# A change to a kernel

A Trainium2 kernel in raw Bass. Each change is traced through the code before it is run; then its result is given, and at the end why.

## The inputs

From the reference program:

~~~python
D_MODEL = 2048
BATCH = 1
SEQ = 256
DEPTH = 1
D_MIX = D_MODEL
D_POOL = D_MIX // 2
POOL_WINDOWS = (2, 4, 8, 16)
N_POOL_GROUPS = len(POOL_WINDOWS)
POOL_GROUP = D_POOL // N_POOL_GROUPS
D_ATTN = D_MIX - D_POOL
HEAD_DIM = 128
N_HEADS = D_ATTN // HEAD_DIM
IDX_HEADS = 16
IDX_DIM = 64
TOPK_MAX = 256
Q_BLOCK = 128
D_FF = 5632
CONV_WIDTH = 3
EPS = 1e-6
D_IN = D_POOL + 3 * D_ATTN + IDX_HEADS * IDX_DIM + IDX_DIM + IDX_HEADS
D_MIX_2 = D_MODEL
CONV_W = D_MIX_2 // 2
CONV_GROUPS = 16
GLA_HEADS = 4
GLA_DV = D_MIX_2 - CONV_W
HEAD_V = GLA_DV // GLA_HEADS
GLA_DK = GLA_DV // 2
HEAD_K = GLA_DK // GLA_HEADS
GATE_RANK = 16
GATE_TAU = 16
CHUNK = 64
CONV_K = 3
D_IN_2 = 3 * CONV_W + 2 * GLA_DK + 2 * GLA_DV + GATE_RANK
_drawn_inputs = setup_inputs
def setup_inputs(seed=0):
    out = dict(first_inputs(seed))
    for name, value in second_inputs(seed + 1).items():
        if name != "x":
            out[name + "_2"] = value
    return out
def setup_inputs(seed=0):
    import zlib
    import numpy as np
    out = dict(_drawn_inputs(seed))
    spreads = {}
    factors = {'pool_scale': 4.679,
     'q_norm_g': 8.0,
     'k_norm_g': 8.0,
     'ffn_norm_g': 4.056,
     'conv_b': 8.0,
     'b_mod_2': 4.57,
     'mix_pre_w_2': 13.27,
     'mix_post_w_2': 40.816,
     'gate_w2_2': 2.964,
     'gate_b_2': 200.0,
     'gla_norm_w_2': 200.0,
     'ffn_pre_w_2': 20.405,
     'ffn_post_w_2': 42.136}
    for name, (base, spread) in spreads.items():
        noise = np.random.default_rng([zlib.crc32(name.encode()), seed]).standard_normal(out[name].shape)
        drawn = base * np.exp(spread * noise) if base else spread * noise
        out[name] = jnp.asarray(drawn.astype(out[name].dtype))
    for name, factor in factors.items():
        out[name] = (out[name] * factor).astype(out[name].dtype)
    return out
~~~

## The kernel

This version passes the check below. Parts that the changes do not touch are left out, as marked.

~~~python
from contextlib import ExitStack
import numpy as np
import concourse.bass as bass
from concourse import mybir
F32 = mybir.dt.float32
F32R = mybir.dt.float32r
ALU = mybir.AluOpType
ACT = mybir.ActivationFunctionType
AX_X = mybir.AxisListType.X
P = 128
D = 2048
S = 256
TT = S // P
KT = D // P
F = 5632
FT = F // P
# ... lines 17 to 25 left out
GLA_DV = 256
# ... lines 27 to 31 left out
BLOCK = 512
KC = 4
CHUNK_EL = KC * BLOCK
HALF = CHUNK_EL // 2
RAW_SLOTS = 4
HL_SLOTS = 4
# ... lines 38 to 45 left out
C_N = C_INV + 64
A_ATTN, A_FFN, A_PSC, A_MPRE, A_FPRE, A_MPOST, A_GB, A_QG, A_KG, A_GLA, A_CW = 0, 16, 32, 40, 56, 72, 88, 92, 93, 94, 96
# ... lines 48 to 67 left out
        self.n0, self.m0, self.b0 = len(order), m0, block
# ... lines 69 to 71 left out
        self.pairs, self.rest, self.m0, self.n0, self.unit = [], None, None, None, None
# ... lines 73 to 94 left out
        ph.m0, ph.n0 = count["g"], len(order)
# ... lines 96 to 110 left out
ORDER, PH = plan()
# ... lines 112 to 120 left out
def two_blocks(nc, consts, x_in, xT_in, cols_in, rests, out, w):
    with ExitStack() as ctx:
# ... lines 123 to 125 left out
        def sem(name):
            if name not in sems:
                sems[name] = ctx.enter_context(nc.semaphore(name))
            return sems[name]
        raw = sb("raw", [P, RAW_SLOTS, CHUNK_EL])
        w_hi = sb("w_hi", [P, HL_SLOTS, HALF], F32R)
        w_lo = sb("w_lo", [P, HL_SLOTS, HALF], F32R)
        x = sb("x", [P, TT, D])
        a_hl = sb("a_hl", [P, KT, 2, S], F32R)
        con = sb("con", [P, C_N])
# ... lines 136 to 139 left out
        a_hi, a_lo = a_hl[:, :, 0, :], a_hl[:, :, 1, :]
# ... lines 141 to 144 left out
        ps = ctx.enter_context(nc.psum_tensor("ps", [P, 4096], F32))
        def reg(at, n):
            return region[:, at:at + n]
        def main(g):
            return ps[:, 1024 * g:1024 * (g + 1)]
        SIDE = 2048
        def side(b, n=512):
            return ps[:, SIDE + 512 * b:SIDE + 512 * b + n]
        def quad(g):
            return ps[:, 2048 * g:2048 * (g + 1)]
        def turn_bank(p, k):
            if p in (1, 3):
                return side(k % 4)
            n = (4, 5, 0, 1, 2, 3, 4, 5)[k]
            return side(n) if n < 4 else main(1)[:, 512 * (n - 4):512 * (n - 3)]
        def turned_there(p, k):
            return k - (4 if p in (1, 3) else 6)
        ident = con[:, C_ID:C_ID + P]
        ones = con[:, C_ONE:C_ONE + P]
        tri = con[:, C_TRI:C_TRI + P]
        def colA(r, n=1):
            return col[:, 0, r:r + n]
        def colB(r, n=1):
            return col[:, 1, r:r + n]
        def sm(at, n=1):
# ... lines 170 to 182 left out
        hn = reg(0, 4096).rearrange("p (t d) -> p t d", t=TT)
        xt = reg(4096, 4096).rearrange("p (k s) -> p k s", k=KT)
# ... lines 185 to 228 left out
        a_raw = region_r[:, 10240:18432].rearrange("p (k l s) -> p k l s", k=KT, l=2)
# ... lines 230 to 242 left out
        hi_ready = sem("hi_ready")
        lo_ready = sem("lo_ready")
        w_used = sem("w_used")
# ... lines 246 to 257 left out
        K_ORDER = {name: (0, 1, 2, 3) for name in RUNS}
# ... lines 259 to 281 left out
        def down_end(name):
            return 2 * (PH[name].m0 + FT)
        block = ctx.enter_context(nc.Block())
        @block.sync
        def _(sp):
            def slot_free(n, r=0, stride=16):
# ... lines 288 to 290 left out
                if kind == "g":
                    sp.wait_ge(lo_ready, 2 * (at + 1) + r * stride)
# ... lines 293 to 296 left out
            def load_columns(n, src):
                if n < 2:
                    dst = raw[:, n, :].rearrange("p (k n) -> p k n", k=KC)
                    src = src.rearrange("(k p) n -> p k n", p=P)
                    for kk in ((0, 1), (1, 2)) if n == 0 else ((0, 2),):
                        sp.dma_start(dst[:, slice(*kk), :], src[:, slice(*kk), :]).then_inc(sem(f"raw_part{n}{kk[0]}"), 16)
                        load_xT({(0, 1): 1, (1, 2): 2, (0, 2): 4}[kk])
                    sp.dma_start(dst[:, 2:4, :], src[:, 2:4, :]).then_inc(raw_full[n], 16)
# ... lines 305 to 310 left out
                if n == 3:
                    sp.dma_start(con[:, 0:C_LVL], consts[:, 0:C_LVL]).then_inc(sem("con_first"), 16)
            def load_xT(i):
                a, b = XT_PIECES[i]
                sp.dma_start(xt[:, a:b, :].rearrange("p k s -> p (k s)"), xT_in[:, KT + S * a:KT + S * b]).then_inc(sem(f"xt_loaded{i}"), 16)
# ... lines 316 to 361 left out
            def load_parameters():
                load_rest("in1")
                sp.dma_start(col.rearrange("p n r -> p (n r)"), cols_in).then_inc(sem("cols_loaded"), 16)
                sp.dma_start(con[:, C_LVL:C_N], consts[:, C_LVL:C_N]).then_inc(sem("con_rest"), 16)
                sp.dma_start(c_row[:], w["c_2"].rearrange("(o d) -> o d", o=1).partition_broadcast(P)).then_inc(sem("c_loaded"), 16)
            def load_pool():
                sp.wait_ge(w_used, 2 * (PH["in1"].rest + 1))
# ... lines 369 to 387 left out
        def _(act):
            seq = [0]
            def link(ins):
                seq[0] += 1
                ins.then_inc(sem("act_step"), 1)
                act.wait_ge(sem("act_step"), seq[0])
            def round_half(m, half, r=0, raw_add=0):
# ... lines 395 to 399 left out
                if hh >= HL_SLOTS:
                    act.wait_ge(w_used, hh - HL_SLOTS + 1 + r * 16)
                nc.scalar.activation(w_hi[:, hh % HL_SLOTS, :], raw[:, n % RAW_SLOTS, half * HALF:(half + 1) * HALF], ACT.Copy).then_inc(hi_ready, 1)
            def rest_rounds(name, cols):
                act.wait_ge(sem(f"rest_{name}"), 16)
                n_el = KT * cols // 2
                for half in range(2):
                    hh = 2 * PH[name].rest + half
                    act.wait_ge(w_used, hh - HL_SLOTS + 1)
                    nc.scalar.activation(w_hi[:, hh % HL_SLOTS, 0:n_el], REST[name][:, half * n_el:(half + 1) * n_el],
                                         ACT.Copy).then_inc(hi_ready, 1)
# ... lines 411 to 434 left out
            def low_out_halved(name, i0, blk, sub):
                sub = int(sub)
                pair, n = PH[name].pairs[i0], halved_before(name, i0, blk)
                act.wait_ge(w_used, 2 * (pair.m0 + 4 * blk + 2 * (sub + 1)))
                if n:
                    act.wait_ge(sem("halved_first"), n) if sub == 0 else act.wait_ge(epi_done, pair.b0 + blk)
                nc.scalar.activation(low_half_block(name, sub), main(sub).rearrange("p (f l s) -> p f l s", f=2, l=2)[:, :, 1, :],
                                     ACT.Copy).then_inc(sem("halved_low"), 1)
# ... lines 443 to 464 left out
            def normed_part(p, c):
                act.wait_ge(sem("rstd_ready"), 2 * p)
                cols = slice(BLOCK * c, BLOCK * (c + 1))
                nc.scalar.activation(hn[:, 1, cols], x[:, 1, cols], ACT.Copy, scale=sm(RSTD + 2 * p + 1)).then_inc(sem("hn_act"), 1)
            def fill_first(name):
# ... lines 470 to 473 left out
                rounded(0).then_inc(sem("hi_tile"), 1)
                act.wait_ge(sem("raw_part00"), 16)
                nc.scalar.activation(w_hi[:, 0, first], raw[:, 0, first], ACT.Copy).then_inc(sem("w_tile"), 1)
                act.wait_ge(sem("raw_part01"), 16)
                nc.scalar.activation(w_hi[:, 0, BLOCK:HALF], raw[:, 0, BLOCK:HALF], ACT.Copy).then_inc(hi_ready, 1)
# ... lines 479 to 481 left out
                for kk in range(2):
                    part = slice(BLOCK * kk, BLOCK * (kk + 1))
                    nc.scalar.activation(w_hi[:, 1, part], raw[:, 0, HALF + BLOCK * kk:HALF + BLOCK * (kk + 1)],
                                         ACT.Copy).then_inc(hi_ready if kk else sem("w_tile"), 1)
                    if kk == 0:
                        act.wait_ge(sem("xt_loaded2"), 16)
                    rounded(2 + kk).then_inc(act_hi if kk else sem("hi_tile"), 1)
# ... lines 489 to 501 left out
            def deviation_row():
                act.wait_ge(sem("sum_spread"), 1)
                nc.scalar.activation(rstd_row[0], side(3)[:, 0:S], ACT.Sqrt, bias=sm(EPS_AT), scale=1.0 / D).then_inc(sem("sd_row"), 1)
            def fill_up(k, gain):
                act.wait_ge(sem("turned"), k + 1)
                for kk in range(2):
                    kt = 2 * k + kk
                    nc.scalar.activation(xt_up[:, kt, :], side(k % 4)[:, S * kk:S * (kk + 1)], ACT.Copy,
                                         scale=gain[:, kt:kt + 1]).then_inc(sem("xt_up"), 1)
                act.wait_ge(sem("xt_up"), 2 * k + 2)
                nc.scalar.activation(a_raw_up[:, 2 * k:2 * k + 2, 0, :], xt_up[:, 2 * k:2 * k + 2, :], ACT.Copy).then_inc(act_hi, 1)
            def rstd_to_row():
                act.wait_ge(sem("rstd_spread"), 1)
                nc.scalar.activation(rstd_row[1], side(0)[:, 0:S], ACT.Copy).then_inc(sem("rstd_out"), 1)
            def scaled_hi(n, src, k):
                act.wait_ge(sem("xt_scaled"), 8 * n + k + 1)
                nc.scalar.activation(a_hi[:, 2 * k:2 * k + 2, :], src[:, 2 * k:2 * k + 2, :], ACT.Copy).then_inc(act_hi, 1)
            def norm(p, name, scale, shift=None):
                def evict(k):
                    act.wait_ge(sem("turned"), 8 * (p - 1) + k + 1)
                    for kk in range(2):
                        kt = 2 * k + kk
                        ins = nc.scalar.activation(xt[:, kt, :], turn_bank(p, k)[:, S * kk:S * (kk + 1)], ACT.Identity,
                                                   bias=shift[:, kt:kt + 1], scale=scale[:, kt:kt + 1])
                    ins.then_inc(sem("xt_act"), 1)
                    act.wait_ge(sem("xt_act"), 4 * (p - 2) + k // 2 + 1)
                normed_part(p, 1)
                for k in range(KT // 2):
                    if shift is None:
                        act.wait_ge(sem("turned"), 8 * (p - 1) + k + 1)
                        for kk in range(2):
                            kt = 2 * k + kk
# ... lines 534 to 542 stand in the diff
                        if k % 2:
                            evict(k)
                        else:
                            act.wait_ge(sem("xt_dve"), 5 * (p - 2) + k // 2 + 2)
                        ins = nc.scalar.activation(a_hi[:, 2 * k:2 * k + 2, :], xt[:, 2 * k:2 * k + 2, :], ACT.Copy)
                    ins.then_inc(act_hi, 1)
                    if 2 <= k <= 5:
                        lead(name, (k,))
                    if k == 2:
                        normed_part(p, 3)
            def split_mixed(src, kts):
                for k in kts:
                    at = 2 * (k % 4)
                    nc.scalar.activation(a_hi[:, 2 * k:2 * k + 2, :], src[:, at:at + 2, :], ACT.Copy).then_inc(act_hi, 1)
            def epi_z(ph, blk, i0, i, r):
                if ph is PH["in1"] and i0 == 0:
                    return
                act.wait_ge(w_used, block_end(ph, i0, blk) + 16 * r)
                act.wait_ge(epi_done, ph.pairs[i0].b0 + blk)
                nc.scalar.activation(z[:, bass.ds(2 * i + blk, 1), :].rearrange("p b n -> p (b n)"), main(blk), ACT.Copy).then_inc(epi_done, 1)
            def epi_none(ph, blk, i0, i, r):
                pass
            def low_out(q, ph, blk, i0, i, r):
                n = q * 22 + 2 * i0 + blk
                act.wait_ge(w_used, block_end(ph, i0, blk) + 16 * r)
                if n >= 2:
                    act.wait_ge(sem("up_summed"), n - 1 + 2 * r)
                nc.scalar.activation(up_low[blk], quad(blk).rearrange("p (f l s) -> p f l s", f=4, l=2)[:, :, 1, :],
                                     ACT.Copy).then_inc(sem("up_low"), 1)
            def last_tap(q, ph, blk, i0, i, r, tiles):
                layer = q + 1
                dst = (c_gate, c_val)[blk]
# ... lines 575 to 579 left out
                for f in tiles:
                    tap = col[:, last, bass.ds(4 * i + f + FT * blk, 1)]
                    bias = col[:, 3, bass.ds(4 * i + f + FT * blk, 1)] if layer == 1 else 0.0
                    nc.scalar.activation(dst[:, f, :], up_sum[blk][:, f, :], ACT.Identity, bias=bias,
                                         scale=tap).then_inc(sem("conv_first"), 1)
# ... lines 585 to 609 left out
            def down(name, q, up_name):
                ph, ended = PH[name], (PH[up_name], 1, 10, 10, 0)
                def split_g(j, kt):
                    nc.scalar.activation(a_hi[:, j % 4, :], g[:, bass.ds(kt, 1), :].rearrange("p f s -> p (f s)"),
                                         ACT.Copy).then_inc(sem("g_hi"), 1)
                act.wait_ge(w_used, 2 * (BEFORE_DOWN[name].m0 + 5))
# ... lines 616 to 628 left out
                with act.Fori(0, (FT - 4) // DOWN_BODY) as r:
                    for j in range(DOWN_BODY):
                        act.wait_ge(w_used, 2 * (ph.m0 + j + 1) + 16 * r)
# ... lines 632 to 643 left out
            def rectify(n):
                K = P * (n // 8 + 1)
# ... lines 646 to 650 left out
            def qk_out(n):
                dst, wcol = ((kT, colA(A_KG)), (qT, colA(A_QG)))[n // 4]
                b, t = divmod(n % 4, 2)
                act.wait_ge(sem("qk_turned"), n + 1)
                nc.scalar.activation(dst[:, 4 * b:4 * b + 4, t * P:(t + 1) * P], side(n % 4).rearrange("p (h s) -> p h s", h=4),
                                     ACT.Copy, scale=wcol).then_inc(sem("qkT_ready"), 1)
            def soft_exp(u):
# ... lines 658 to 660 left out
                nc.scalar.activation(s, s, ACT.Exp, scale=HD ** -0.5).then_inc(sem("p_exp"), 1)
            def probs_out(u):
                act.wait_ge(sem("p_turned"), u + 1)
                nc.scalar.activation(pT[u], side(u % 3), ACT.Copy).then_inc(sem("pT_ready"), 1)
            def attn_out(n):
                t, hg, b, _ = ATTEND[n]
                act.wait_ge(sem("pv_done"), n + 1)
                nc.scalar.activation(yT_attn[:, 4 * hg:4 * hg + 4, t * P:(t + 1) * P], side(b).rearrange("p (h s) -> p h s", h=4),
                                     ACT.Copy).then_inc(sem("yT_attn_ready"), 1)
            def pool_out(e):
                act.wait_ge(sem("pool_mixed"), e + 1)
                for f in (2 * e, 2 * e + 1):
                    nc.scalar.activation(yT_pool[:, f, :], pool_bank(e)[:, S * (f % 2):S * (f % 2 + 1)], ACT.Copy,
                                         scale=colA(A_PSC + f)).then_inc(sem("yT_pool_ready"), 1)
            def mixer1(at):
# ... lines 676 to 689 left out
                if at == 12:
                    act.wait_ge(sem("widx_turned"), 1)
                    nc.scalar.activation(sm(WIDX, TT * IDX_HEADS), side(2, TT * IDX_HEADS), ACT.Copy).then_inc(sem("widx_ready"), 1)
# ... lines 693 to 718 left out
            act.wait_ge(w_used, 2 * PH["out1"].m0)
# ... lines 720 to 787 left out
            def mixer2(at):
                if at == 7:
                    nc.scalar.activation(region_r[0:GATE_ROWS, 18432:18432 + 512 + S], con[0:GATE_ROWS, 0:512 + S], ACT.Copy,
                                         scale=0.0).then_inc(sem("stack_zero"), 1)
                if at == 8:
                    act.wait_ge(sem("gate_loaded"), 16)
                    act.wait_ge(sem("stack_zero"), 1)
                    for row in (0, 64):
                        nc.scalar.activation(w_stack[row:row + GATE_RANK, :], gate_w2, ACT.Copy).then_inc(sem("gate_hi"), 1)
                if at == 10:
                    act.wait_ge(w_used, 2 * (PH["in2"].rest + 1))
                    for row in (0, 32):
                        nc.scalar.activation(a_stack[row:row + GATE_RANK, :], side(0)[0:GATE_RANK, 0:S], ACT.Copy).then_inc(sem("alrT_hi"), 1)
                if at == 14:
                    act.wait_ge(sem("gate_mm"), 1)
                    for h in range(GLA_HEADS):
                        nc.scalar.activation(xg[:, h, :], ps[:, SIDE + S * h:SIDE + S * (h + 1)], ACT.Identity,
                                             bias=colA(A_GB + h)).then_inc(sem("xg_ready"), 1)
                if at == 17:
                    nc.scalar.activation(sm(E_LAST), ones[:, 0:1], ACT.Exp)
                if at == 15:
# ... lines 809 to 811 left out
                    nc.scalar.activation(ta, ta, ACT.Ln, bias=ones[:, 0:1]).then_inc(sem("ln_ready"), 1)
                if at >= 18 and at % 2 == 0 and (at - 18) // 2 < len(LEVELS):
                    act.wait_ge(sem("lvl_diff"), (at - 18) // 2 + 1)
                    link(nc.scalar.activation(reg(A1, 1024), reg(A1, 1024), ACT.Abs))
                    nc.scalar.activation(reg(A1, 1024), reg(A1, 1024), ACT.Exp, scale=-1.0).then_inc(sem("lvl_exp"), 1)
# ... lines 817 to 819 left out
                if at in (39, 43):
                    b = (at - 39) // 4
                    act.wait_ge(sem("ccx_ready"), b + 1)
                    for f in range(4 * b, 4 * b + 4):
                        nc.scalar.activation(cx[:, f, :], cc[:, f, :], ACT.Copy, scale=colA(A_CW + 16 + f)).then_inc(sem("mix_tap"), 1)
                if at == 39:
                    act.wait_ge(sem("o_done"), 1)
                    nc.scalar.activation(o_gla.rearrange("p t h e -> p (t h e)"), ps[:, SIDE:SIDE + 2048], ACT.Copy).then_inc(sem("o_out"), 1)
# ... lines 828 to 836 left out
                if at == 46:
                    act.wait_ge(sem("o_turned"), 1)
                    for f in range(8):
                        nc.scalar.activation(yT_gla[:, f, :], ps[:, SIDE + S * f:SIDE + S * (f + 1)], ACT.Copy,
                                             scale=colA(A_GLA + f % 2)).then_inc(sem("yT_gla_ready"), 1)
            pairs("in2", epi_z, GATE_RANK, mixer2)
            act.wait_ge(sem("yT_gla_ready"), 8)
            nc.scalar.activation(a_first[:, :, 0, :], yT_gla[:, 0:2, :], ACT.Copy).then_inc(act_hi, 1)
            lead("out2", range(3))
            last_epi("in2", epi_z)
            act.wait_ge(w_used, 2 * PH["out2"].m0)
# ... lines 848 to 852 left out
            def epi_sums(ph, blk, i0, i, r):
                act.wait_ge(w_used, block_end(ph, i0, blk))
                j = 2 * i0 + blk
                for t in range(TT):
                    square(main(blk)[:, BLOCK * t:BLOCK * (t + 1)], BLOCK * (2 * j + t), P_SS + 4 * t + j).then_inc(sem(f"post_sq{t}"), 1)
            pairs("out2", epi_sums)
            for t in range(TT):
                act.wait_ge(sem("out2_first"), 1) if t == 0 else act.wait_ge(w_used, 2 * PH["up2"].m0)
                square(main(1)[:, BLOCK * t:BLOCK * (t + 1)], BLOCK * (6 + t), LAST + 8 + t).then_inc(sem(f"post_sq{t}"), 1)
# ... lines 862 to 879 left out
            for t in range(TT):
                for n in range(4):
                    if t == 1 and n == 3:
                        act.wait_ge(w_used, down_end("down2"))
                    else:
                        act.wait_ge(sem("down2_bank"), 4 * t + n + 1)
                    at = D * t + BLOCK * n
                    square(ps[:, at:at + BLOCK], at, E_SS + 4 * t + n if n < 3 else LAST + 10 + t).then_inc(sem(f"end_sq{t}"), 1)
                post_deviation(2 + t)
        @block.vector
        def _(dve):
            v = nc.vector
            seq = [0]
            def link(ins):
                seq[0] += 1
                ins.then_inc(sem("dve_step"), 1)
                dve.wait_ge(sem("dve_step"), seq[0])
            def low_half(m, half, r=0):
                n, hh = RAW_OF[m], 2 * m + half
                dve.wait_ge(hi_ready, hh + 1 + r * 16)
                v.tensor_tensor(w_lo[:, hh % HL_SLOTS, :], raw[:, n % RAW_SLOTS, half * HALF:(half + 1) * HALF],
                                w_hi[:, hh % HL_SLOTS, :].bitcast(F32), ALU.subtract).then_inc(lo_ready, 1)
            def rest_lows(name, cols):
                n_el = KT * cols // 2
                for half in range(2):
                    hh = 2 * PH[name].rest + half
                    dve.wait_ge(hi_ready, hh + 1)
                    v.tensor_tensor(w_lo[:, hh % HL_SLOTS, 0:n_el], REST[name][:, half * n_el:(half + 1) * n_el],
                                    w_hi[:, hh % HL_SLOTS, 0:n_el].bitcast(F32), ALU.subtract).then_inc(lo_ready, 1)
# ... lines 909 to 949 left out
            def sum_halved(name, i0, blk, sub):
                dve.wait_ge(sem("halved_low"), 2 * halved_before(name, i0, blk) + sub + 1)
                v.tensor_tensor(z[:, 2 * i0 + blk, BLOCK * sub:BLOCK * (sub + 1)].rearrange("p (f s) -> p f s", f=2),
                                main(sub).rearrange("p (f l s) -> p f l s", f=2, l=2)[:, :, 0, :], low_half_block(name, sub),
                                ALU.add).then_inc(epi_done if sub else sem("halved_first"), 1)
            def last_epi(name, epi):
                i = RUNS[name][-1][1] - 1
                epi(PH[name], 1, i, i, 0)
# ... lines 958 to 964 left out
            def normed(p, t, cols):
                v.tensor_scalar(hn[:, t, cols], x[:, t, cols], sm(RSTD + 2 * p + t), None, ALU.mult).then_inc(sem("hn_dve"), 1)
            HALVES = (slice(0, D // 2), slice(D // 2, D))
            def normed_block(p, c):
                normed(p, 1, slice(BLOCK * c, BLOCK * (c + 1)))
            def norm(p, name, scale, shift=None):
                f = FILL[name]
# ... lines 972 to 979 stand in the diff
                    if shift is None:
                        for kk in range(2):
                            kt = 2 * k + kk
                            ins = v.scalar_tensor_tensor(out=a_lo[:, kt, :], in0=turn_bank(p, k)[:, S * kk:S * (kk + 1)],
                                                         scalar=scale[:, kt:kt + 1], in1=a_hi[:, kt, :].bitcast(F32),
                                                         op0=ALU.mult, op1=ALU.subtract)
                    else:
                        if k % 2 == 0:
                            dve.wait_ge(sem("xt_dve"), 5 * (p - 2) + k // 2 + 2)
                        ins = v.tensor_tensor(a_lo[:, 2 * k:2 * k + 2, :], xt[:, 2 * k:2 * k + 2, :],
                                              a_hi[:, 2 * k:2 * k + 2, :].bitcast(F32), ALU.subtract)
                    ins.then_inc(act_ready, 1)
                def evict(k):
                    dve.wait_ge(sem("turned"), 8 * (p - 1) + k + 1)
                    for kk in range(2):
                        kt = 2 * k + kk
                        ins = v.tensor_scalar(xt[:, kt, :], turn_bank(p, k)[:, S * kk:S * (kk + 1)], scale[:, kt:kt + 1],
                                              shift[:, kt:kt + 1], ALU.mult, ALU.add)
                        if k == 0 and kk == 0:
                            ins.then_inc(sem("xt_dve"), 1)
                    ins.then_inc(sem("xt_dve"), 1)
# ... lines 1001 to 1026 left out
            def epi_scaled(ph, blk, i0, i, r):
                if i0:
                    return
                dve.wait_ge(w_used, block_end(ph, i0, blk))
# ... lines 1031 to 1033 left out
            def epi_residual(ph, blk, i0, i, r):
                dve.wait_ge(w_used, block_end(ph, i0, blk))
                j = 2 * i0 + blk
                xs = x[:, :, BLOCK * j:BLOCK * (j + 1)]
                v.tensor_tensor(xs, main(blk).rearrange("p (t n) -> p t n", t=TT), xs, ALU.add).then_inc(epi_done, 1)
# ... lines 1039 to 1046 left out
            def tap(q, ph, blk, i0, i, r, j):
                row = ((4, 5), (7, 8))[q][j]
                shift = 2 - j
                dst = (c_gate, c_val)[blk]
                n = q * 22 + 2 * i0 + blk
                dve.wait_ge(sem("conv_first" if j else "conv_second"), 4 * n + 4 + 8 * r)
                for f in range(4):
                    ins = v.scalar_tensor_tensor(
                        out=dst[:, f, shift:], in0=up_sum[blk][:, f, 0:S - shift], scalar=col[:, row, bass.ds(4 * i + f + FT * blk, 1)],
                        in1=dst[:, f, shift:], op0=ALU.mult, op1=ALU.add)
                    if j:
                        ins.then_inc(sem("conv_second"), 1)
                    elif f == 3:
                        ins.then_inc(epi_done, 1)
# ... lines 1061 to 1091 left out
            def down(name, q, up_name):
                ph, up_ph = PH[name], PH[up_name]
                def split_g(j, kt, r):
                    dve.wait_ge(sem("g_hi"), FT * q + j + 1 + DOWN_BODY * r)
                    v.tensor_tensor(a_lo[:, j % 4, :], g[:, bass.ds(kt, 1), :].rearrange("p f s -> p (f s)"),
                                    a_hi[:, j % 4, :].bitcast(F32), ALU.subtract).then_inc(sem("g_split"), 1)
# ... lines 1098 to 1118 left out
            def fill_first(name):
# ... lines 1120 to 1123 left out
                for h in range(2):
                    at = HALF * h
                    if h == 0:
                        dve.wait_ge(sem("hi_tile"), 1)
                        remaining(0).then_inc(sem("first_ready"), 1)
                    dve.wait_ge(sem("w_tile"), h + 1)
                    v.tensor_tensor(w_lo[:, h, first], raw[:, 0, at:at + BLOCK], w_hi[:, h, first].bitcast(F32),
                                    ALU.subtract).then_inc(sem("w_tile_low"), 1)
                    if h == 1:
                        dve.wait_ge(sem("hi_tile"), 2)
                        remaining(2).then_inc(sem("first_ready"), 1)
                    dve.wait_ge(hi_ready, h + 1)
                    v.tensor_tensor(w_lo[:, h, BLOCK:HALF], raw[:, 0, at + BLOCK:at + HALF], w_hi[:, h, BLOCK:HALF].bitcast(F32),
                                    ALU.subtract).then_inc(lo_ready, 1)
# ... lines 1138 to 1157 left out
            def rstd_diagonal(n, t):
                reciprocal(n, t)
                v.tensor_scalar(rstd_diag[t], ident, sm(RSTD + 2 * n + t), None, ALU.mult).then_inc(sem("diag_ready"), 1)
            def scaled(n, src, k):
                dve.wait_ge(sem("rstd_out"), n + 1)
                if n == 0:
                    for kt in (2 * k, 2 * k + 1):
                        ins = v.scalar_tensor_tensor(out=xt[:, kt, :], in0=xt[:, kt, :], scalar=gain_first[:, kt:kt + 1], in1=rstd_row[0],
# ... lines 1166 to 1189 left out
            def index_sum(n):
                t, b = divmod(n, 8)
                K = P * (t + 1)
                dve.wait_ge(sem("relu_ready"), n + 1)
                for j in range(2):
# ... lines 1195 to 1200 left out
                    ins = v.scalar_tensor_tensor(out=iscore[:, t, 0:K], in0=rel, scalar=wcol, in1=iscore[:, t, 0:K],
# ... lines 1202 to 1207 left out
            def reach(t):
                K = P * (t + 1)
# ... lines 1210 to 1212 left out
            def best(t, rounds):
                K = P * (t + 1)
# ... lines 1215 to 1217 left out
            def left(t):
                K = P * (t + 1)
# ... lines 1220 to 1440 left out
            def mix_taps(b, j, shift):
# ... lines 1442 to 1445 left out
                for f in range(4 * b, 4 * b + 4):
                    v.scalar_tensor_tensor(out=cx[:, f, shift:], in0=cc[:, f, 0:S - shift], scalar=colA(A_CW + 8 * j + f),
                                           in1=cx[:, f, shift:], op0=ALU.mult, op1=ALU.add).then_inc(sem("mix_tap"), 1)
# ... lines 1449 to 1502 left out
            def gated_out(t, j, blk):
                cols = slice(BLOCK * j, BLOCK * (j + 1))
                return v.tensor_tensor(y[:, t, cols], main(blk)[:, BLOCK * t:BLOCK * (t + 1)], g_row[:, cols], ALU.mult)
# ... lines 1506 to 1516 left out
                dve.wait_ge(sem("post_sd"), n + 1)
                link(v.reciprocal(sm(P_RSTD + n), sm(P_SD + n)))
            def add_gated(t, n, c):
                cols = slice(BLOCK * c, BLOCK * (c + 1))
                return v.scalar_tensor_tensor(out=x[:, t, cols], in0=y[:, t, cols], scalar=sm(P_RSTD + n), in1=x[:, t, cols],
                                              op0=ALU.mult, op1=ALU.add)
            pairs("out2", epi_gated)
# ... lines 1524 to 1530 stand in the diff
            for c in range(4):
# ... lines 1532 to 1538 stand in the diff
            for c in range(4):
                add_gated(1, 1, c).then_inc(sem("x3_new"), 1)
            mean_part(3, 1)
            reciprocal(3, 0)
            normed(3, 0, HALVES[0])
            dve.wait_ge(sem("scales_ready"), 2)
            norm(3, "up2", sm(SCALE_F, KT), modc[:, 48:64])
            def last_row(at):
                if at == 41:
                    gains(colB(B_FPOST, KT), 80)
            up("up2", 1, last_row)
            down("down2", 1, "up2")
# ... lines 1551 to 1557 stand in the diff
                    v.tensor_tensor(y[:, t, cols], ps[:, at:at + BLOCK], g_row[:, cols], ALU.mult).then_inc(sem("y_gated"), 1)
                post_rstd(2 + t)
                dve.wait_ge(sem("y_gated"), 1 + 4 * (t + 1))
                for c in range(4):
                    add_gated(t, 2 + t, c).then_inc(sem("x_out"), 1)
        @block.gpsimd
        def _(pool):
            gp = nc.gpsimd
            seq = [0]
            def link(ins):
                seq[0] += 1
                ins.then_inc(sem("pool_step"), 1)
# ... lines 1570 to 1600 left out
        def _(pe):
            mmul = nc.tensor.matmul
# ... lines 1603 to 1606 left out
            def rest(name, cols):
                a = a_raw if name == "in1" else a_hl
                for half in range(2):
                    hh = 2 * PH[name].rest + half
                    pe.wait_ge(lo_ready, hh + 1)
                    for kk in range(KT // 2):
                        kt = KT // 2 * half + kk
                        wc = slice(kk * cols, (kk + 1) * cols)
                        mm = three(side(0)[0:cols, 0:S], w_hi[:, hh % HL_SLOTS, wc], w_lo[:, hh % HL_SLOTS, wc], a[:, kt, 0, :],
                                   a[:, kt, 1, :], kt == 0, kt == KT - 1)
                    mm.then_inc(w_used, 1)
            def half_T(dst, hh, kts, first, last, tiles=range(TT), a=None):
                for kk, kt in enumerate(kts):
                    hi, lo = (a_hi[:, kt, :], a_lo[:, kt, :]) if a is None else (a[:, kk, 0, :], a[:, kk, 1, :])
                    for t in tiles:
                        tok = slice(t * P, (t + 1) * P)
                        wc = slice(kk * BLOCK, (kk + 1) * BLOCK)
                        mm = three(dst[:, t * BLOCK:(t + 1) * BLOCK], hi[:, tok], lo[:, tok],
                                   w_hi[:, hh % HL_SLOTS, wc], w_lo[:, hh % HL_SLOTS, wc],
                                   first and kk == 0, last and kk == len(kts) - 1)
                return mm
            def half_W(dst, hh, kts, first, last, pair_done=None):
                a = a_hl if hh >= 16 else a_raw
                for kk, kt in enumerate(kts):
# ... lines 1631 to 1637 stand in the diff
                        if kk:
                            pe.wait_ge(act_ready, hh + 1)
                    for ft in range(4):
                        wc = slice(kk * BLOCK + ft * P, kk * BLOCK + (ft + 1) * P)
# ... lines 1642 to 1659 stand in the diff
                def rounded():
# ... lines 1661 to 1667 stand in the diff
                            pe.wait_ge(epi_done, bank_free)
                        mm = mmul(dst[:, BLOCK * ft:BLOCK * (ft + 1)], w_hi[:, hh % HL_SLOTS, columns(kk, ft)],
                                  a[:, kts[kk], :, :].rearrange("p l s -> p (l s)"), start=first and kk == 0,
                                  stop=last and kk == len(kts) - 1, skip_group_check=True)
                    return mm
                def remaining():
                    pe.wait_ge(lo_ready, hh + 1 + 16 * r)
                    for kk, kt in enumerate(kts):
                        for ft in range(4):
                            mm = mmul(dst[:, BLOCK * ft + S:BLOCK * (ft + 1)], w_lo[:, hh % HL_SLOTS, columns(kk, ft)], a[:, kt, 0, :],
                                      start=False, stop=False, skip_group_check=True)
# ... lines 1679 to 1684 left out
            def half_S(dst, hh, kts, first, last):
                def columns(kk, ft):
                    return slice(kk * S + ft * P, kk * S + (ft + 1) * P)
                def rounded():
                    for kk, kt in enumerate(kts):
# ... lines 1690 to 1694 left out
                def remaining():
                    pe.wait_ge(lo_ready, hh + 1)
# ... lines 1697 to 1706 left out
            def by_tokens(name, pair):
                for t in range(TT):
                    for c in (2, 3):
                        for half in range(2):
                            hh = 2 * (pair.m0 + 4 + c) + half
                            if t == 0:
                                pe.wait_ge(lo_ready, hh + 1)
                            kts = [KC * K_ORDER[name][c] + 2 * half + kk for kk in range(2)]
                            mm = half_T(main(1), hh, kts, False, c == 3 and half == 1, (t,))
                            if t == 1:
                                mm.then_inc(w_used, 1)
# ... lines 1718 to 1723 left out
            def pairs(name, narrow=0, between=None, summed=None, norm=None):
                ph = PH[name]
                f = FILL[name]
                def body(i0, i, r, layout):
                    pair = ph.pairs[i0]
                    for blk in range(2):
                        b = pair.b0 + blk
                        if layout == "M":
# ... lines 1732 to 1740 left out
                            pe.wait_ge(epi_done, b - 1 + 2 * r)
                        if layout == "T" and blk == 0 and (halved(name, i0 - 1) or i0 == 0 and name == "out2"):
                            pe.wait_ge(sem("halved_first"), halved_before("in2" if name == "out2" else name, 6 if name == "out2" else i0, 0))
                        if layout == "S" and halved_before(name, i0, blk):
                            pe.wait_ge(sem("halved_first"), halved_before(name, i0, blk))
                        tail = name in ("out1", "out2") and i0 == 1 and blk == 1
                        for c in range(2 if tail else BLOCK_CHUNKS):
# ... lines 1748 to 1758 stand in the diff
                                begin, end = c + half == 0, c == BLOCK_CHUNKS - 1 and half == 1
                                if layout == "S":
                                    if c == 2 and half == 0:
                                        pe.wait_ge(epi_done, b)
                                    kts = [2 * KC * (c % 2) + KC * half + kk for kk in range(KC)]
                                    mm = half_S(main(c // 2), hh, kts, c % 2 + half == 0, c % 2 + half == 2)
                                elif layout == "M":
                                    early = name == "up1" and i0 == 0
                                    mm = half_M(quad(blk), hh, kts, begin, end, r, a_raw_up if early else a_hl,
                                                pair.b0 if early and blk == 0 and begin else None, pair_done)
                                elif name == "out2" and begin:
                                    mm = half_T(main(blk), hh, kts, begin, end, a=a_first)
                                elif layout == "W":
                                    mm = half_W(main(blk), hh, kts, begin, end, pair_done)
                                else:
                                    mm = half_T(main(blk), hh, kts, begin, end)
                                mm.then_inc(w_used, 1)
                                if norm is not None and i0 == 0 and blk == 0 and c < 2:
                                    for k in LATE[norm][2 * c + half]:
                                        if norm == 1:
                                            turn_block(k)
                                            continue
# ... lines 1781 to 1791 left out
            def down(name, q):
                ph = PH[name]
                def half_down(j, half, r, tiles=range(TT)):
                    hh = 2 * (ph.m0 + j) + half
                    pe.wait_ge(lo_ready, hh + 1 + 16 * r)
# ... lines 1797 to 1804 left out
                def both(j, r):
                    pe.wait_ge(sem("g_split"), FT * q + j + 1 + DOWN_BODY * r)
                    for half in range(2):
                        half_down(j, half, r).then_inc(w_used, 1)
# ... lines 1809 to 1814 left out
                for j in range(2):
                    for half in range(2):
                        half_down(j, half, 0, (1,)).then_inc(w_used, 1)
# ... lines 1818 to 1825 left out
                for t in range(TT):
                    tok = slice(t * P, (t + 1) * P)
                    for n in range(4):
                        bank = ps[:, t * D + n * BLOCK:t * D + (n + 1) * BLOCK]
                        wc = slice(n % 2 * BLOCK, (n % 2 + 1) * BLOCK)
                        for j in last:
                            slot = (2 * (ph.m0 + j) + n // 2) % HL_SLOTS
# ... lines 1833 to 1835 left out
                            if t == 0 and n % 2 == 0:
                                pe.wait_ge(lo_ready, 2 * (ph.m0 + j) + n // 2 + 1)
                            mm = mmul(bank, a_hi[:, j % 4, tok], w_hi[:, slot, wc], start=False, stop=False, skip_group_check=True)
                            if t == 1 and n in (1, 3) and end:
                                mm.then_inc(w_used, 1)
                            mm = mmul(bank, a_hi[:, j % 4, tok], w_lo[:, slot, wc], start=False, stop=False, skip_group_check=True)
                            if t == 1 and n == 3 and end:
                                mm.then_inc(w_used, 1)
                            mm = mmul(bank, a_lo[:, j % 4, tok], w_hi[:, slot, wc], start=False, stop=end, skip_group_check=True)
                        if t == 1 and n == 3:
                            mm.then_inc(w_used, 1)
                        else:
                            mm.then_inc(sem(f"{name}_bank"), 1)
            def keep_busy(n):
                for _ in range(n):
                    mmul(main(0)[:, 512:768], ident, con[:, 0:256], start=True, stop=True, skip_group_check=True)
            def turn_block(k):
                pe.wait_ge(epi_done, blocks_before("out1") + (k // 2 + 1 if k < 6 else 4))
                if k >= 4:
                    pe.wait_ge(act_ready, 8 * FILL["up1"] + k - 3)
                for t in range(TT):
                    for kk in range(2):
                        at = S * kk + P * t
                        mm = nc.tensor.transpose(side(k % 4)[:, at:at + P], x[:, t, (2 * k + kk) * P:(2 * k + kk + 1) * P], ident)
                mm.then_inc(sem("turned"), 1)
            def turn(p, t, ks):
                for k in ks:
                    if t == 0:
                        pe.wait_ge(sem("hn_dve"), 4 * (p - 2) + (3 if p == 3 and k > 3 else k // 4 + 1))
                        if turned_there(p, k) >= 0:
                            pe.wait_ge(act_ready, 8 * (0, 0, 5, 7)[p] + turned_there(p, k) + 1)
                        if p == 2 and 2 <= k < 6:
                            pe.wait_ge(sem("x2_new"), 6 if k < 4 else 8)
                    elif k // 2 % 2:
                        pe.wait_ge(sem("hn_act"), 2 * (p - 2) + k // 4 + 1)
                    else:
                        pe.wait_ge(sem("hn_dve"), 4 * (p - 2) + (4 if k > 3 else 2 if p == 3 else 3))
                    for kk in range(2):
                        at = S * kk + P * t
                        mm = nc.tensor.transpose(turn_bank(p, k)[:, at:at + P], hn[:, t, (2 * k + kk) * P:(2 * k + kk + 1) * P], ident)
                    if t == 1:
                        mm.then_inc(sem("turned"), 1)
            pe.wait_ge(sem("blank"), 1)
            for _ in range(7):
                mmul(main(0)[:, 512:768], reg(0, P), reg(0, S), start=True, stop=True, skip_group_check=True)
            def spread_sums():
                pe.wait_ge(sem("con_first"), 16)
                pe.wait_ge(sem("squares_added"), 1)
                for kk in range(2):
                    mm = mmul(side(3)[:, 0:S], ones, squares[:, S * kk:S * (kk + 1)], start=kk == 0, stop=kk == 1, skip_group_check=True)
                mm.then_inc(sem("sum_spread"), 1)
            def spread_rstd():
                pe.wait_ge(sem("diag_ready"), TT)
                for t in range(TT):
                    mm = mmul(side(0)[:, t * P:(t + 1) * P], ones, rstd_diag[t], start=True, stop=True, skip_group_check=True)
                mm.then_inc(sem("rstd_spread"), 1)
            def index_scores(n):
                t, b = divmod(n, 8)
                K = P * (t + 1)
# ... lines 1895 to 2026 left out
            def mixer2(at):
                if at == 11:
                    pe.wait_ge(sem("alrT_ready"), 1)
                    pe.wait_ge(sem("gate_lo"), 1)
                    for h in range(GLA_HEADS):
                        mm = mmul(ps[:, SIDE + S * h:SIDE + S * (h + 1)], w_stack[:, h * HD:(h + 1) * HD], a_stack, start=True, stop=True,
                                  skip_group_check=True)
# ... lines 2034 to 2038 left out
                if at == 37:
                    pe.wait_ge(sem("lvl_sum"), len(LEVELS))
                    sc = reg(A5, 1024).rearrange("p (h t i) -> p h t i", h=GLA_HEADS, t=TT)
                    for t in range(TT):
                        for h in range(GLA_HEADS):
                            dst = side(2 * t, 1024)[:, GLA_DV * h:GLA_DV * (h + 1)]
# ... lines 2045 to 2065 left out
def columns(v):
    return v.reshape(-1, P).T
# ... lines 2068 to 2107 left out
~~~

## The check

Each version is built for the chip and then run in the instruction-level simulator with its race detector on. The run must end, and the outputs must be finite and agree with the reference within bounds. A version can fail by a data race, a semaphore race, a deadlock, NaN or inf, wrong values, a read of memory that it has not written, or a refusal by the build. The simulator fills memory that was never written with NaN and refuses most reads of bytes that still belong to an earlier tile.

## Change 1, to the kernel above

~~~diff
--- before.py
+++ after.py
@@ -534,9 +534,10 @@
                             ins = nc.scalar.activation(a_hi[:, kt, :], turn_bank(p, k)[:, S * kk:S * (kk + 1)], ACT.Copy,
                                                        scale=scale[:, kt:kt + 1])
                     elif k == 0:
+                        act.wait_ge(sem("turned"), 8 * (p - 1) + 1)
                         for kk in range(2):
-                            act.wait_ge(sem("xt_dve"), 5 * (p - 2) + kk + 1)
-                            ins = nc.scalar.activation(a_hi[:, kk, :], xt[:, kk, :], ACT.Copy)
+                            ins = nc.scalar.activation(a_hi[:, kk, :], turn_bank(p, 0)[:, S * kk:S * (kk + 1)], ACT.Identity,
+                                                       bias=shift[:, kk:kk + 1], scale=scale[:, kk:kk + 1])
                             if kk == 0:
                                 ins.then_inc(sem("shifted_hi"), 1)
                     else:
@@ -972,8 +973,10 @@
                 def lows(k):
                     if shift is not None and k == 0:
                         dve.wait_ge(sem("shifted_hi"), p - 1)
+                        dve.wait_ge(sem("xt_dve"), 5 * (p - 2) + 1)
                         v.tensor_tensor(a_lo[:, 0, :], xt[:, 0, :], a_hi[:, 0, :].bitcast(F32), ALU.subtract).then_inc(sem("shifted_lo"), 1)
                         dve.wait_ge(act_hi, 8 * f + 1)
+                        dve.wait_ge(sem("xt_dve"), 5 * (p - 2) + 2)
                         v.tensor_tensor(a_lo[:, 1, :], xt[:, 1, :], a_hi[:, 1, :].bitcast(F32), ALU.subtract).then_inc(act_ready, 1)
                         return
                     dve.wait_ge(act_hi, 8 * f + k + 1)
@@ -1524,7 +1527,7 @@
             scales(SCALE_F, colA(A_FPRE, KT), 64)
             for t in range(TT):
                 post_mean(P_SS, t, t)
-            dve.wait_ge(sem("post_sq0"), 4)
+            dve.wait_ge(sem("out2_first"), 1)
             gated_out(0, 3, 1).then_inc(sem("y_gated"), 1)
             post_rstd(0)
             dve.wait_ge(sem("y_gated"), 1)
@@ -1532,7 +1535,7 @@
                 add_gated(0, 0, c).then_inc(sem("x3_new"), 1)
             lead("up2", range(1))
             mean_part(3, 0)
-            dve.wait_ge(sem("post_sq1"), 4)
+            dve.wait_ge(w_used, 2 * PH["up2"].m0)
             gated_out(1, 3, 1).then_inc(epi_done, 1)
             post_rstd(1)
             dve.wait_ge(epi_done, blocks_before("up2"))
@@ -1551,7 +1554,10 @@
             dve.wait_ge(sem("row_ready"), 32)
             for t in range(TT):
                 for n in range(4):
-                    dve.wait_ge(sem(f"end_sq{t}"), n + 1)
+                    if t == 1 and n == 3:
+                        dve.wait_ge(w_used, down_end("down2"))
+                    else:
+                        dve.wait_ge(sem("down2_bank"), 4 * t + n + 1)
                     cols, at = slice(BLOCK * n, BLOCK * (n + 1)), D * t + BLOCK * n
                     if n == 2:
                         post_mean(E_SS, t, 2 + t)
@@ -1631,7 +1637,12 @@
                     if pair_done and kk:
                         pe.wait_ge(act_ready, pair_done)
                     if hh == 0 and kk == 0:
-                        first_tile(dst)
+                        pe.wait_ge(sem("hi_tile"), 1)
+                        pe.wait_ge(sem("w_tile"), 1)
+                        first_tile(dst, a_raw, 0, (sem("w_tile_low"), 1), (sem("first_ready"), 1))
+                        continue
+                    if pair_done and kk == 0:
+                        first_tile(dst, a_hl, hh % HL_SLOTS, (lo_ready, hh + 1), (sem("shifted_lo"), 1))
                         continue
                     if hh < 2:
                         pe.wait_ge(lo_ready if kk else sem("first_ready"), hh + 1)
@@ -1642,18 +1653,16 @@
                         mm = three(dst[:, ft * S:(ft + 1) * S], w_hi[:, hh % HL_SLOTS, wc], w_lo[:, hh % HL_SLOTS, wc],
                                    a[:, kt, 0, :], a[:, kt, 1, :], first and kk == 0 and ft % 2 == 0, last and kk == len(kts) - 1)
                 return mm
-            def first_tile(dst):
-                def four(weights, l, start):
+            def first_tile(dst, a, slot, weights_low, low):
+                def four(weights, l, start=False):
                     for ft in range(4):
-                        mmul(dst[:, ft * S:(ft + 1) * S], weights[:, 0, ft * P:(ft + 1) * P], a_raw[:, 0, l, :], start=start and ft % 2 == 0,
+                        mmul(dst[:, ft * S:(ft + 1) * S], weights[:, slot, ft * P:(ft + 1) * P], a[:, 0, l, :], start=start and ft % 2 == 0,
                              stop=False, skip_group_check=True)
-                pe.wait_ge(sem("hi_tile"), 1)
-                pe.wait_ge(sem("w_tile"), 1)
                 four(w_hi, 0, True)
-                pe.wait_ge(sem("first_ready"), 1)
-                four(w_hi, 1, False)
-                pe.wait_ge(sem("w_tile_low"), 1)
-                four(w_lo, 0, False)
+                pe.wait_ge(*weights_low)
+                four(w_lo, 0)
+                pe.wait_ge(*low)
+                four(w_hi, 1)
             def half_M(dst, hh, kts, first, last, r, a=a_hl, bank_free=None, pair_done=None):
                 def columns(kk, ft):
                     return slice(kk * BLOCK + ft * P, kk * BLOCK + (ft + 1) * P)
@@ -1661,7 +1670,16 @@
                     tiles = [(kk, ft) for kk in range(len(kts)) for ft in range(4)]
                     if bank_free:
                         tiles.sort(key=lambda tile: tile[1] == 3)
+                    if pair_done:
+                        for l in range(2):
+                            if l:
+                                pe.wait_ge(sem("shifted_lo"), 2)
+                            for ft in range(4):
+                                mmul(dst[:, BLOCK * ft + S * l:BLOCK * ft + S * (l + 1)], w_hi[:, hh % HL_SLOTS, columns(0, ft)],
+                                     a[:, kts[0], l, :], start=l == 0, stop=False, skip_group_check=True)
                     for n, (kk, ft) in enumerate(tiles):
+                        if pair_done and n < 4:
+                            continue
                         if pair_done and n == 4:
                             pe.wait_ge(act_ready, pair_done)
                         if bank_free and n == 6:
@@ -1748,11 +1766,12 @@
                             for half in range(2):
                                 hh = 2 * (pair.m0 + 4 * blk + c) + half
                                 if hh > 1:
-                                    pe.wait_ge(hi_ready if layout in ("M", "S") and half == 0 else lo_ready, hh + 1 + 16 * r)
+                                    rounded_only = layout in ("M", "S") and half == 0 or norm == 2 and i0 + blk + c + half == 0
+                                    pe.wait_ge(hi_ready if rounded_only else lo_ready, hh + 1 + 16 * r)
                                 pair_done = None
                                 if norm in (2, 3) and i0 + blk + c + half == 0:
                                     pair_done = 8 * f + 1
-                                    pe.wait_ge(sem("shifted_lo"), norm - 1)
+                                    pe.wait_ge(sem("shifted_hi"), norm - 1)
                                 elif hh > 1 and blk == 0 and (i0 == 0 or name in ("in1", "up1") and i0 == 1):
                                     pe.wait_ge(act_ready, 8 * (f + i0) + 2 * c + half + 1)
                                 kts = [KC * K_ORDER[name][c] + 2 * half + kk for kk in range(2)]
~~~

### Trace

**Step 1. Hunks in order.**
- H1 (ScalarE `norm`, k = 0 with shift): `a_hi[:, kk]` is now computed from PSUM `turn_bank(p, 0)` with Identity, bias and scale, behind `turned`. The waits on `xt_dve` are removed.
- H2 (VectorE `lows(0)`): two waits on `xt_dve` are added.
- H3: before `gated_out(0, 3, 1)`, the wait on `post_sq0` becomes a wait on `out2_first`.
- H4: before `gated_out(1, 3, 1)`, the wait on `post_sq1` becomes a wait on `w_used`.
- H5: in the final loop, the wait on `end_sq{t}` becomes a wait on `down2_bank` or `w_used`. It touches all eight banks of `ps`.
- H6 (`half_W`): two calls of `first_tile`, one of them new for `pair_done`.
- H7: `first_tile` takes parameters, and the order becomes hi·hi, lo·hi, hi·lo.
- H8 (`half_M`): the first K-tile is split into two 256-column halves, with a wait on `shifted_lo` ≥ 2.
- H9 (`pairs`): the first half of norm 2 waits on `hi_ready`, and `shifted_lo` becomes `shifted_hi`.

**Step 2. H1, banks and order.** A bank is 512 fp32 columns of `ps`. With p = 2, k = 0: n = 4, so `turn_bank` is `main(1)[:, 0:512]`, columns 1024–1535, bank 2. With p = 3 it is `side(0)`, columns 2048–2559, bank 4.

ScalarE now runs `act.wait_ge(sem("turned"), 8 * (p - 1) + 1)`, which is 9 for p = 2 and 17 for p = 3. It then reads columns 0–255 and 256–511 of that bank on all 128 partitions.

VectorE's `evict(0)` runs `dve.wait_ge(sem("turned"), 8 * (p - 1) + k + 1)`, the same value, and reads the same two halves. Its `if k == 0 and kk == 0` increment shows it is called for k = 0; the call sites are left out.

Question: does anything order these two readers? Before the change, ScalarE read only SBUF `xt` here, behind `xt_dve`. That wait is gone, and no printed line replaces it. `shifted_hi` orders only `lows(0)` after ScalarE, and `lows(0)` needs `xt_dve` 1 and 2 from `evict(0)`, so the evict comes earlier in VectorE's stream.

Both engines are released by one increment of the transpose. The Trainium skill, page "PSUM — Partial Sum Buffer", states that two engines on one bank and quadrant at once collide, read against read included and even on disjoint columns. It also states that colliding readers get wrong data. This is an unordered bank conflict, first met at p = 2 on bank 2.

**Step 3. H1, operands and writers.** ScalarE may read PSUM. `bias=shift[...]` and `scale=scale[...]` are [128, 1] pointers, and the output is `a_hi` in SBUF, so all are legal.

Who writes `scale` before this read? For p = 3 it is `sm(SCALE_F, KT)`, written by VectorE's `scales`, and VectorE waits on `scales_ready` ≥ 2 before `norm(3, ...)`. ScalarE previously first read `scale` at k = 1, after `xt_dve` waits. In the body of `norm`, k = 0 now has only `turned`, plus `rstd_ready` ≥ 2p from `normed_part(p, 1)`. `scales` precedes `reciprocal(3, 0)` in VectorE's stream, but the lines that signal `rstd_ready` are left out, so this stays open.

Bank reuse: TensorE's turn into this bank at k = 4 (p = 3) or k = 6 (p = 2) waits on `act_ready` 8f + 1. That comes from the second subtraction of `lows(0)`, which follows `act_hi` 8f + 1, carried by ScalarE's kk = 1 read. The overwrite is therefore ordered.

**Step 4. H2.** `evict(0)` increments `xt_dve` twice, and the evicts for k = 2, 4, 6 once each, which gives 5 per norm and matches `5 * (p - 2)`. The waits are 1 and 2 for p = 2, and 6 and 7 for p = 3. They order VectorE's reads of `xt[:, 0]` and `xt[:, 1]` after its own writes. `a_lo = xt − a_hi` absorbs any rounding difference between the two engines, so the values hold.

**Step 5. H3 and H4.** `gated_out(t, 3, 1)` reads `main(1)[:, 512t:512(t+1)]`: bank 2 for t = 0 and bank 3 for t = 1. ScalarE runs `act.wait_ge(sem("out2_first"), 1) if t == 0 else act.wait_ge(w_used, 2 * PH["up2"].m0)`, then `square(main(1)[:, BLOCK * t:BLOCK * (t + 1)], ...)` with an increment of `post_sq{t}`.

Count: `epi_sums` gives three increments per t (j = 0, 1, 2), and this square is the fourth. The old wait for 4 thus placed VectorE after ScalarE's read of that bank.

Is the data ready? Yes, both new waits follow TensorE's last write. Is the bank exclusive? No: both engines now start on the same semaphore value and read the same bank, giving two more unordered conflicts. The body of `post_rstd` waits on `post_sd`, but that comes after `gated_out`.

**Step 6. H5.**
- t = 0, n = 0: both engines wait on `down2_bank` ≥ 1 and read columns 0–511, bank 0.
- t = 1, n = 0: both wait on ≥ 5 and read columns 2048–2559, bank 4.
- t = 1, n = 3: both wait on `down_end("down2")` and read bank 7.

`down2_bank` reaches 7, and the largest wait is 4 + 2 + 1 = 7, so no wait hangs. Each of these three banks is again read by two engines with no order between them.

A removed wait matters further. At n = 2, `post_mean(E_SS, t, 2 + t)` was preceded by `end_sq{t}` ≥ 3, covering ScalarE's squares into `E_SS + 4t + n` for n = 0..2. That order is gone from the printed lines. The body of `post_mean` is left out, so a read-after-write race there is possible and not shown.

**Step 7. H6 and H7, hh = 0.** hi·hi follows `hi_tile` and `w_tile`. lo·hi follows `w_tile_low` 1, and hi·lo follows `first_ready` 1. VectorE produces both without waiting on TensorE, so no cycle arises. `start` at ft = 0 and 2 opens each bank once, and ft = 1 and 3 overwrite on cleared bits. The three products are the same set as before.

**Step 8. H6 and H9, norm 2.** hi·hi follows `hi_ready` hh + 1 and `shifted_hi` 1, which cover `w_hi` and `a_hi[:, 0]`. lo·hi follows `lo_ready` hh + 1, and hi·lo follows `shifted_lo` 1. kk = 1 waits on `act_ready`, with `lo_ready` already passed. The index `a[:, 0]` equals `kts[0]` for the printed `K_ORDER` (0, 1, 2, 3); lines that might alter it are left out. The destination `main(0)`, banks 0–1, is apart from bank 2, so these writes are ordered and disjoint.

**Step 9. H8, norm 3.** l = 0 writes columns 512ft to 512ft + 255 with `start=True`, clearing the bits of bank ft. l = 1 follows `shifted_lo` 2 and writes the upper 256 columns with `start=False`, overwriting on cleared bits and setting them. With `bank_free` None the list is unsorted, so n < 4 is exactly kk = 0 and is skipped. n = 4 waits on `act_ready` and accumulates over 512 columns, and `remaining` adds to the upper half. `quad(0)` covers banks 0–3, while the turns use banks 4–7. The sum equals the old one.

**Step 10. Weighing.** The TensorE hunks close on their waits, and no deadlock or illegal operand appears. H1, H3, H4 and H5 each leave ScalarE and VectorE reading one PSUM bank with nothing ordering them, and this missing order holds on every schedule. The first met is bank 2 in norm 2 at k = 0. The open points, `scale` in step 3 and `post_mean` in step 6, would also be data races. The remaining doubt is whether the detector reports read-against-read conflicts, which the Trainium skill does not say. The forecast is a data race by PSUM bank conflict.

Verdict before the run: it fails with a data race (chance of passing: 30 in 100).

### Result

The version failed with a data race.

~~~text
PsumBankConflict: PSUM bank conflict (core 0): Activation READ(ps) and the earlier DVE READ(ps) both use PSUM bank 2, partitions 0-31, and nothing orders them: the earlier instruction is DVE instruction #953 and engine Activation is only synchronized with DVE instructions through #951.
Prior Instruction I-5225 : DVE TensorScalarPtr out=[dt.float32@region_set+4352:[[23200, 128], [1, 256]]] in=[dt.float32@ps_set+1280:[[4096, 128], [1, 256]], dt.float32@small_set+49:[[344, 128], [1, 1]], dt.float32@modc_set+1:[[96, 128], [1, 1]]] op0=AluOpType.mult reverse0=False op1=AluOpType.add reverse1=False apply_transpose=False is_tensor_scalar_addr=False is_scalar_tensor_tensor=False is_tensor_tensor_scan=False negate_second_output=False  update:S[xt_dve]++1
Current Instruction I-2393 : ACT Activation wait:S[turned]>=9 out=[dt.float32r@a_hl_set:[[8192, 128], [1, 256]]] in=[dt.float32@ps_set+1024:[[4096, 128], [1, 256]], dt.float32@modc_set:[[96, 128], [1, 1]], dt.float32@small_set+48:[[344, 128], [1, 1]], 0] func=ActivationFunctionType.Identity  update:S[shifted_hi]++1
~~~

## Trying a fix

Step 2 found it: DVE #953 is `evict(0)` reading columns 1280–1535, and the `turned` >= 9 Activation reads bank 2. `evict(0)` must wait for `act_hi`, preserving the early direct rounding. Steps 5 and 6 name the same slip; their `post_sq` and `end_sq` waits return.

~~~diff
--- before.py
+++ after.py
@@ -995,4 +995,6 @@
                 def evict(k):
                     dve.wait_ge(sem("turned"), 8 * (p - 1) + k + 1)
+                    if k == 0:
+                        dve.wait_ge(act_hi, 8 * f + 1)
                     for kk in range(2):
                         kt = 2 * k + kk
@@ -1528,5 +1530,5 @@
             for t in range(TT):
                 post_mean(P_SS, t, t)
-            dve.wait_ge(sem("out2_first"), 1)
+            dve.wait_ge(sem("post_sq0"), 4)
             gated_out(0, 3, 1).then_inc(sem("y_gated"), 1)
             post_rstd(0)
@@ -1536,5 +1538,5 @@
             lead("up2", range(1))
             mean_part(3, 0)
-            dve.wait_ge(w_used, 2 * PH["up2"].m0)
+            dve.wait_ge(sem("post_sq1"), 4)
             gated_out(1, 3, 1).then_inc(epi_done, 1)
             post_rstd(1)
@@ -1555,8 +1557,5 @@
             for t in range(TT):
                 for n in range(4):
-                    if t == 1 and n == 3:
-                        dve.wait_ge(w_used, down_end("down2"))
-                    else:
-                        dve.wait_ge(sem("down2_bank"), 4 * t + n + 1)
+                    dve.wait_ge(sem(f"end_sq{t}"), n + 1)
                     cols, at = slice(BLOCK * n, BLOCK * (n + 1)), D * t + BLOCK * n
                     if n == 2:
~~~

ScalarE's k = 0 reads need `turned` but no `xt_dve`, so they can raise `act_hi` and release `evict(0)` without a cycle. The restored waits order the other shared banks and also cover the squares that `post_mean` likely reads. The remaining risk is a second ordering fault in left-out lines, such as the writer of `scale` or `shift`, or an earlier user of `xt`. A pass is likelier than not. Chance of passing: 80 in 100.

The patched version passed the check.

The run confirms the order that `evict(0)` now takes from `act_hi`, and that its wait closes no cycle; the patched version was not run on a chip. This cures the fault and keeps ScalarE's direct read and the TensorE hunks. It gives up VectorE's overlap with those reads and the change's three early starts behind `out2_first`, `w_used` and `down2_bank`. No run tested those three restorations alone. That `post_mean` reads the squares remains a guess at left-out lines.

## Why change 1 failed

The rule comes from the Trainium skill, page "PSUM — Partial Sum Buffer": two engines on one bank and quadrant collide, read against read and disjoint columns included. In the kernel before the change, ScalarE read only SBUF `xt` here, behind `xt_dve`. By that page, if the two reads overlap in time, a chip raises `PSUM_COLLISION` and the readers mostly get wrong data.

The trace in hindsight. Step 2 decided it, and it holds. The first result settles step 10's doubt: the detector does report read against read. It also confirms that `evict(0)` runs at p = 2, which step 2 inferred because the call sites are left out. The conflicts of steps 5 and 6 were never reached by a run, since the check stopped earlier and the patch then took their lines back. The patched version keeps step 3's early use of `scale` and step 8's use of `a[:, 0]`, and it passed, so neither brought a fault there. The question about `post_mean` in step 6 stays open, because the patch restores the `end_sq{t}` wait before it.

To carry over. When a change moves an engine's read from an SBUF copy to PSUM, or swaps a wait on another reader's semaphore for a wait on TensorE's, list every other engine's reads and writes of the same bank and 32-partition quadrant that could run at the same time, and find the wait that orders each pair. Data being ready does not make the bank exclusive.
